# A change to a kernel

A Trainium2 kernel in Tile. Each change is traced through the code before it is run; then its result is given, and at the end why.

## The inputs

From the reference program:

~~~python
D_MODEL = 1024
BATCH = 1
SEQ = 512
DEPTH = 4
CHUNK = 64
QBLOCK = 128
ROPE_THETA = 10000.0
EPS = 1e-6
N_MIXERS = 3
N_A = (DEPTH + 2) // 3
N_B = (DEPTH + 1) // 3
N_C = DEPTH // 3
A_WIDTH = D_MODEL
CONV_WIDTH = 3
B_HEADS = 16
B_HEAD_DIM = 64
B_WIDTH = B_HEADS * B_HEAD_DIM
IDX_HEADS = 8
IDX_DIM = 64
IDX_ROPE_DIM = 32
TOPK_MAX = 256
B_IN_COLS = 4 * B_WIDTH + IDX_HEADS * IDX_DIM + IDX_DIM + IDX_HEADS
C_HEADS = 16
C_Q_LORA = 384
C_KV_LORA = 256
C_NOPE = 64
C_ROPE = 32
C_V = 64
C_QK = C_NOPE + C_ROPE
C_WIDTH = C_HEADS * C_V
C_IN_COLS = C_Q_LORA + C_KV_LORA + C_ROPE + C_WIDTH
DEPTH_2 = 1
CTX_LEN = 256
GRID_W = 64
NA_HEADS = 8
HEAD_DIM = 64
NA_WIDTH = NA_HEADS * HEAD_DIM
NA_WIN_ROWS = 8
NA_WIN_COLS = 16
GM_GROUPS = 8
GM_CHUNK = 128
GM_WIDTH = D_MODEL // 2
GM_GROUP_DIM = GM_WIDTH // GM_GROUPS
PEER_HEADS = 8
PEER_N_KEYS = 128
PEER_EXPERTS = PEER_N_KEYS * PEER_N_KEYS
PEER_TOPK = 16
PEER_QDIM = 256
PEER_HALF = PEER_QDIM // 2
PEER_BLOCK = 128
def setup_inputs(seed=0):
    out = dict(first_inputs(seed))
    for name, value in second_inputs(seed + 1).items():
        if name != "x":
            out[name + "_2"] = value
    return out
def setup_inputs(seed=0):
    import zlib
    import numpy as np
    out = dict(_drawn_inputs(seed))
    spreads = {}
    factors = {'a_conv_b': 2.838,
     'b_norm': 4.298,
     'b_q_norm': 8.0,
     'b_k_norm': 8.0,
     'c_norm': 8.0,
     'c_q_lat_norm': 8.0,
     'c_kv_lat_norm': 8.0,
     'c_q_norm': 8.0,
     'c_k_norm': 8.0,
     'ctx_2': 8.0,
     'c_ctx_2': 5.755,
     'ada_b_2': 4.896,
     'norm1_g_2': 28.963,
     'norm2_g_2': 200.0,
     'na_rpb_2': 200.0,
     'gm_ln_g_2': 200.0,
     'gm_bs_2': 64.0,
     'w_proj_a_2': 3.868,
     'final_g_2': 180.287,
     'peer_u_2': 2.773}
    for name, (base, spread) in spreads.items():
        noise = np.random.default_rng([zlib.crc32(name.encode()), seed]).standard_normal(out[name].shape)
        drawn = base * np.exp(spread * noise) if base else spread * noise
        out[name] = __import__('jax').numpy.asarray(drawn.astype(out[name].dtype))
    for name, factor in factors.items():
        out[name] = (out[name] * factor).astype(out[name].dtype)
    return out
~~~

## The kernel

This version passes the check below. Parts that the changes do not touch are left out, as marked.

~~~python
import itertools
import numpy as np
from contextlib import ExitStack, contextmanager
import concourse.bacc as bacc
import concourse.bass as bass
import concourse.tile as tile
from concourse import bass_utils, mybir
from concourse._compat import with_exitstack
F32 = mybir.dt.float32
F32R = mybir.dt.float32r
I32 = mybir.dt.int32
U32 = mybir.dt.uint32
AF = mybir.ActivationFunctionType
OP = mybir.AluOpType
AX = mybir.AxisListType
PSUM = bass.MemoryType.PSUM
D = 1024
KD = 8
S = 512
NT = 4
EPS = 1e-6
BIG = 1e30
AHEAD = 21
MORE = 12
EARLY = 4
CLOCK = (0.9, 2.5, 1.2)
SGB = 10
TD = 3
ND = TD * 128
BY_ACT = (2, 6)
S_AT = (1, 5)
CAND = [(a, 16 // (a + 1)) for a in range(8)]
class Stream:
    def __init__(self, nc, pools, units, ahead_load, ahead_split):
        self.nc, (self.raw, self.hi, self.lo) = nc, pools
        self.more = None
        self.units, self.pos, self.loaded, self.split = units, 0, 0, 0
        self.al, self.asp = ahead_load, ahead_split
        self.r, self.hl = {}, {}
    def pump(self):
        nc = self.nc
        while self.loaded < min(len(self.units), self.pos + self.al):
            key, ap = self.units[self.loaded]
            pool = self.more if self.more and self.loaded % 3 == 0 else self.raw
            t = pool.tile([128, ap.shape[1]], F32, name="wraw")
            nc.sync.dma_start(t, ap)
            self.r[self.loaded] = t
            self.loaded += 1
            self._split(self.pos + self.asp)
        self._split(self.pos + self.asp)
    def _split(self, upto):
        nc = self.nc
        while self.split < min(self.loaded, upto):
            t = self.r.pop(self.split)
            n = t.shape[1]
            h = self.hi.tile([128, n], F32R, name="whi")
            nc.scalar.activation(h, t, AF.Copy)
            l = self.lo.tile([128, n], F32R, name="wlo")
            nc.vector.tensor_tensor(l, t, h.bitcast(F32), OP.subtract)
            self.hl[self.split] = (h, l)
            self.split += 1
    def next(self, key):
        assert self.units[self.pos][0] == key, (self.units[self.pos][0], key)
        self.pos += 1
        self.pump()
        return self.hl.pop(self.pos - 1)
@with_exitstack
def program(ctx, tc, A, out, upto=99, dbg=None):
    nc = tc.nc
    V, SC, G, PE = nc.vector, nc.scalar, nc.gpsimd, nc.tensor
    dbg = dbg or {}
    const = ctx.enter_context(tc.tile_pool(name="const", bufs=1))
    bigp = ctx.enter_context(tc.tile_pool(name="big", bufs=5))
    wraw = ctx.enter_context(tc.tile_pool(name="wraw", bufs=2))
    whi = ctx.enter_context(tc.tile_pool(name="whi", bufs=4))
    wlo = ctx.enter_context(tc.tile_pool(name="wlo", bufs=4))
    sm = ctx.enter_context(tc.tile_pool(name="sm", bufs=2))
    w2 = ctx.enter_context(tc.tile_pool(name="w2", bufs=8))
    psp = {}
    @contextmanager
    def layer_pools(l):
        g = 2 if l in (1, 2) else 3
        with tc.tile_pool(name=f"g{l}", bufs=g, space=PSUM) as psp["g"], tc.tile_pool(name=f"a{l}", bufs=8 - g, space=PSUM) as psp["a"]:
            with tc.tile_pool(name=f"layer{l}", bufs=1) as lp:
                yield lp
    dram = ctx.enter_context(tc.tile_pool(name="dram", bufs=1, space=bass.MemoryType.DRAM))
    def big(shape, dt, name):
        return bigp.tile(shape, dt, name=name, tag="big")
    def bank(shape=(128, S), pool="a"):
        return psp[pool].tile(list(shape), F32, name="bank" + pool, tag="bank" + pool)
    def gbank():
        return bank(pool="g")
    def tmp(shape, dt=F32, name="w2"):
        return w2.tile(shape, dt, name=name, tag="w2")
    ldp = ctx.enter_context(tc.tile_pool(name="ld", bufs=2))
    def loaded(src, shape=(128, S), pool=None):
        t = pool.tile(list(shape), F32, name="z") if pool else ldp.tile(list(shape), F32, name="ld", tag="ld")
        nc.sync.dma_start(t, src)
        return t
    units = []
    def plan(name, order=None):
        a = A[name]
        n = a.shape[0]
        for i in (order if order is not None else range(n)):
            units.append(((name, i), a[i]))
    plan("a_in0")
# ... lines 107 to 133 left out
    for m in range(0, 16, 2):
        plan("p_wq", [m, m + 1])
        plan("p_keys", [m, m + 1])
        if m >= 16 - 2 * EARLY:
            plan("p_u", [m // 2 - 8 + EARLY])
    plan("p_u", list(range(EARLY, AHEAD + MORE)))
    for i in range(128):
        plan("p_v", [i])
        if MORE <= i < 128 - AHEAD:
            plan("p_u", [i + AHEAD])
    W = Stream(nc, (wraw, whi, wlo), units, 4, 2)
    gains = const.tile([128, 53], F32, name="gains")
# ... lines 146 to 152 left out
    ident = const.tile([128, 128], F32, name="ident")
    nc.sync.dma_start(ident, A["ident"])
    ones = const.tile([128, 1], F32, name="ones")
    V.memset(ones, 1.0)
    conv = const.tile([128, 2, 4, KD], F32, name="conv")
    nc.sync.dma_start(conv, A["conv"])
    W.al = 4
    accp = ctx.enter_context(tc.tile_pool(name="acc", bufs=1))
    def rsqrt(v, n, name):
        y = sm.tile([128, n], F32, name="rs_y" + name)
        t = sm.tile([128, n], F32, name="rs_t" + name)
        V.tensor_scalar(y.bitcast(I32), v.bitcast(I32), -0.5, 1597463007.0, OP.mult, OP.add)
        for _ in range(3):
            V.scalar_tensor_tensor(t, y, -0.5, v, OP.mult, OP.mult)
            V.tensor_tensor(t, t, y, OP.mult)
            V.scalar_tensor_tensor(y, t, 1.5, y, OP.add, OP.mult)
        return y
    class Normed:
        def __init__(self, gain, shift=None, n=S, tiles=None, sums=None):
            self.gain, self.shift, self.n, self.tiles, self.sums = gain, shift, n, tiles, sums
            self.src = {}
            if shift is None:
                self.alloc()
        def alloc(self):
            self.h, self.l = self.tiles or (big([128, KD, self.n], F32R, "XH"), big([128, KD, self.n], F32R, "XL"))
        def add(self, k, x):
# ... lines 179 to 184 left out
            if k == 0:
                self.acc = self.sums[0] if self.sums else accp.tile([128, self.n], F32, name="acc", tag="acc")
                SC.activation(self.acc, x, AF.Square)
            else:
                sq = tmp([128, self.n])
                SC.activation(sq, x, AF.Square)
                V.tensor_tensor(self.acc, self.acc, sq, OP.add)
        def form(self, k, ts=slice(None)):
            x = self.src[k][:, ts]
            a = tmp(x.shape)
            V.scalar_tensor_tensor(a, x, self.gain[:, k:k + 1], self.row[:, ts], OP.mult, OP.mult)
            b = self.shift[:, k:k + 1]
            SC.activation(self.h[:, k, ts], a, AF.Identity, bias=b)
            V.scalar_tensor_tensor(self.l[:, k, ts], a, b, self.h[:, k, ts].bitcast(F32), OP.add, OP.subtract)
        def finish(self, row=True):
# ... lines 200 to 203 left out
            v = sm.tile([128, nt], F32, name="nv")
            V.tensor_scalar(v, ps[:, :nt], 1.0 / D, EPS, OP.mult, OP.add)
            self.r = rsqrt(v, nt, "n")
            if row:
# ... lines 208 to 210 left out
                self.row = self.sums[1] if self.sums else accp.tile([128, self.n], F32, name="row", tag="acc")
                SC.activation(self.row, pr[:, :self.n], AF.Copy)
    def gemm_t(ps, w, xh, xl, kk, o=0, ks=None):
        h, l = w
        for k in ks or range(kk):
            a, b = (x[:, o + k * 128:o + (k + 1) * 128] for x in (h, l))
            PE.matmul(ps, a, xh[:, k, :], start=k == 0, stop=False)
            PE.matmul(ps, a, xl[:, k, :], start=False, stop=False)
            PE.matmul(ps, b, xh[:, k, :], start=False, stop=k == kk - 1)
    def gemm_pair(keys, nrm, mix):
        ws, ps = [W.next(k) for k in keys], [gbank() for _ in keys]
        for ks in [[k] for k in range(KD)] if mix else [range(KD)]:
            for a in range(2):
                gemm_t(ps[a], ws[a], nrm.h, nrm.l, KD, ks=ks)
        return ps
    def split(src, h, l, scale=None):
        SC.activation(h, src, AF.Copy)
        V.tensor_tensor(l, src, h.bitcast(F32), OP.subtract)
    def short_conv(j, nrm, after, lp, src, dst, side):
        U = [lp.tile([128, S + 2], F32, name=f"u{i}") for i in range(2)]
        for u in U:
            V.memset(u[:, 0:2], 0.0)
        OH = big([128, KD, S], F32R, "OH")
        OL = big([128, KD, S], F32R, "OL")
        for m in range(KD):
            ps = {}
            for i, part in enumerate(("z", "c", "h", "b")):
# ... lines 238 to 243 left out
                if m == 0 and i == 0:
                    nrm.finish(row=True)
                    r2 = lp.tile([128, S], F32, name="r2")
# ... lines 247 to 269 left out
        out_proj(f"a_out{j}", OH, OL, after, src, dst)
    def out_proj(name, oh, ol, after, src, dst, gate=None):
        for m in range(KD):
            w = W.next((name, m))
# ... lines 274 to 285 left out
    def gain(i):
        return gains[:, 8 * i:8 * i + 8]
    rows = const.tile([128, A["rows"].shape[1]], F32, name="rows")
    def row(name):
        o, n = ROWS[name]
        return rows[:, o:o + n]
    trig = const.tile([128, 2, NT, 48], F32, name="trig")
# ... lines 293 to 315 left out
    def rope_tables(lp, half, lo, g=None, scale=1.0, name="", tiles=None):
        c, s = tiles or (lp.tile([128, NT, 2 * half], F32, name=name + x) for x in "cs")
# ... lines 318 to 329 left out
    def rope(x, c, s, half, nh, out=None):
        n = nh * 2 * half
        a = tmp([128, nh, 2 * half])
        b = tmp([128, nh, 2 * half])
        V.tensor_tensor(a, x, c[:, None, :].to_broadcast([128, nh, 2 * half]), OP.mult)
        V.tensor_tensor(b[:, :, :half], x[:, :, half:], s[:, None, :half].to_broadcast([128, nh, half]), OP.mult)
        V.tensor_tensor(b[:, :, half:], x[:, :, :half], s[:, None, half:].to_broadcast([128, nh, half]), OP.mult)
        V.tensor_tensor(x if out is None else out, a, b, OP.add)
    def rope4(x, c, s, half, nh):
        n = 2 * half
        a = tmp([128, NT, nh, n])
        b = tmp([128, NT, nh, n])
        def bc(y):
            return y[:, :, None, :].to_broadcast([128, NT, nh, y.shape[2]])
        V.tensor_tensor(a, x, bc(c), OP.mult)
        V.tensor_tensor(b[:, :, :, :half], x[:, :, :, half:], bc(s[:, :, :half]), OP.mult)
        V.tensor_tensor(b[:, :, :, half:], x[:, :, :, :half], bc(s[:, :, half:]), OP.mult)
        V.tensor_tensor(x, a, b, OP.add)
    def gemm_n(keys, c, kqs, xh, xl, evac, nt=NT):
        us = [W.next(k) for k in keys]
        blocks = [(h[:, q * c:(q + 1) * c], l[:, q * c:(q + 1) * c]) for (h, l), n in zip(us, kqs) for q in range(n)]
        for t in range(nt):
            ps = gbank()[:, :c]
            for k, (wh, wl) in enumerate(blocks):
                a, b = (x[:, k, t * 128:(t + 1) * 128] for x in (xh, xl))
                PE.matmul(ps, a, wh, start=k == 0, stop=False)
                PE.matmul(ps, a, wl, start=False, stop=False)
                PE.matmul(ps, b, wh, start=False, stop=k == len(blocks) - 1)
            evac(t, ps)
    def gemm_m(key, n, xh, xl, scale, out):
# ... lines 360 to 371 left out
        for t in range(NT):
            out(t, p[:, t * n:(t + 1) * n])
    def pair_t(src):
        p = bank()
        for t in range(NT):
            PE.transpose(p[:, t * 128:(t + 1) * 128], src(t), ident)
        h, l = tmp([128, S], F32R), tmp([128, S], F32R)
        split(p, h, l)
        return h, l
    def dots(o, q, k, qs, ks):
        PE.matmul(o, q[0][qs], k[0][ks], start=True, stop=False)
        PE.matmul(o, q[0][qs], k[1][ks], start=False, stop=False)
        PE.matmul(o, q[1][qs], k[0][ks], start=False, stop=True)
    class Fixed:
        def __init__(self, pool, **tiles):
            self.pool, self.tiles = pool, {n: itertools.cycle(t) for n, t in tiles.items()}
        def tile(self, shape, dt, name, bufs):
            if name not in self.tiles:
                return self.pool.tile(shape, dt, name=name, bufs=bufs)
            return next(self.tiles[name])
    chunk_mask = const.tile([128, S], F32, name="chunk_mask")
    V.memset(chunk_mask, 0.0)
    V.memset(chunk_mask[0:64, S - 64:], BIG)
    def softmax(lg, mask, p, rs):
        mn = sm.tile([128, 1], F32, name="mn", bufs=8)
        V.tensor_tensor_reduce(p, lg, mask, 1.0, 0.0, OP.add, OP.max, mn)
        V.tensor_scalar(mn, mn, -1.0, None, OP.mult)
        SC.activation(p, p, AF.Exp, bias=mn, accum_out=rs)
    def scores(at, q, k, qs, f, masks, rs):
        banks = [bank() for _ in range(3)]
        lg = {3: banks[0], 2: banks[1][:, :384], 0: banks[1][:, 384:], 1: banks[2][:, :256]}
        P = {}
        mn = sm.tile([128, NT], F32, name="mn4")
        for t in lg:
            dots(lg[t], q, k, (qs, slice(t * 128, t * 128 + 128)), (qs, slice(0, 128 * (t + 1))))
        for t in lg:
            P[t] = at.tile([128, 128 * (t + 1)], F32, name=f"p{t}", bufs=2)
# ... lines 409 to 413 left out
    def values(at, po, P, vh, vl):
        todo = []
        for n, blocks in enumerate(((0,), (1, 3), (2,), ())):
            if blocks:
# ... lines 418 to 424 left out
                h, l = (at.tile([128, at_], F32R, name=f"{x}{n}", bufs=2) for x in "hl")
# ... lines 426 to 434 left out
    def attention(at, lp, parts, v, sz, masks, OH, OL, hook):
        P, rs, y = {}, {}, {}
        def first(m, a):
            if a == 0:
                rs[m] = sm.tile([128, 2, NT], F32, name="rs")
            P[m, a] = scores(at, *ops.pop((m, a)), masks, rs[m][:, a])
        def second(m, a):
            if a == 0:
                y[m] = lp.tile([128, S], F32, name="y")
# ... lines 444 to 463 left out
    def spare_of(OH, OL):
        def at(g):
            return [x[:, 6 - g % 2 * 2:8 - g % 2 * 2].rearrange("p a (t d) -> p (a t) d", d=256) for x in (OH, OL)]
        return at
    def sums_inverse(rs):
        V.reciprocal(rs, rs)
        w = tmp([128, NT, 2, 64])
        V.tensor_copy(w, rs.rearrange("p a t -> p t a")[:, :, :, None].to_broadcast([128, NT, 2, 64]))
        p = bank()
        for t in range(NT):
            PE.transpose(p[:, t * 128:(t + 1) * 128], w[:, t].rearrange("p a d -> p (a d)"), ident)
        return p
    def gates_out(name, nrm):
        sz = dram.tile([KD, 128, S], F32, name=name)
        for m in range(KD):
            w = W.next((name, m))
            ps = gbank()
            gemm_t(ps, w, nrm.h, nrm.l, KD)
            z = tmp([128, S])
            V.tensor_tensor(z, ps, nrm.row, OP.mult)
            SC.activation(z, z, AF.Silu)
            nc.sync.dma_start(sz[m], z)
        return sz
    def dsa(nrm, after, lp, src, dst):
        cq, sq_ = rope_tables(lp, 32, 0, row("b_q"), -0.125, "rq")
        ck, sk = rope_tables(lp, 32, 0, row("b_k"), 1.0, "rk")
        QS = big([128, 4096], F32, "QS")
        QI = QS[:, :2048].rearrange("p (t d) -> p t d", t=NT)
        ci, si = rope_tables(lp, 16, 32, tiles=[QS[:, o:o + 128].rearrange("p (t d) -> p t d", t=NT) for o in (3744, 3872)])
        KI = QS[:, 2048:2048 + 544].rearrange("p (t d) -> p t d", t=NT)
        nrm.finish()
        def ev_qi(c):
            def evac(t, ps):
                x = QI[:, t, c * 256:(c + 1) * 256]
                SC.activation(x, ps, AF.Copy, scale=nrm.r[:, t:t + 1])
                x = x.rearrange("p (h d) -> p h d", d=64)[:, :, :32]
                rope(x, ci[:, t], si[:, t], 16, 4)
            return evac
        def ev_ki(t, ps):
            SC.activation(KI[:, t, 64:], ps, AF.Copy, scale=nrm.r[:, t:t + 1])
            rope(KI[:, t, None, 64:96], ci[:, t], si[:, t], 16, 1)
            V.tensor_copy(KI[:, t, :64], KI[:, t, 64:128])
# ... lines 506 to 508 left out
        wi = lp.tile([128, NT, 8], F32, name="wi")
# ... lines 510 to 527 left out
        def topk(t):
            n = 128 * (t + 1)
            x = score[t]
            V.memset(x[0:64, n - 64:n], -3.0e38)
            for _ in range(16):
                m8 = sm.tile([128, 8], F32, name="m8")
                V.max(m8, x)
                V.match_replace(x, m8, x, -3.2e38)
            V.tensor_scalar(x, x, -3.1e38, BIG, OP.is_gt, OP.mult)
            masks[t] = x
        def project(s_):
            qk = []
            for j, (name, c, s) in enumerate((("q2", cq, sq_), ("k2", ck, sk))):
                ss = sm.tile([128, NT, 4], F32, name=f"ss{j}")
                x4 = lp.tile([128, NT, 256], F32, name=name, bufs=2)
                def evac(t, ps):
                    q2 = tmp([128, 4, 64])
                    SC.activation(x4[:, t], ps, AF.Copy, scale=nrm.r[:, t:t + 1])
                    SC.activation(q2.rearrange("p h d -> p (h d)"), ps, AF.Square, scale=nrm.r[:, t:t + 1])
                    V.tensor_reduce(ss[:, t], q2, AX.X, OP.add)
# ... lines 548 to 550 left out
            v = spare(s_) if s_ < 3 else [lp.tile([128, NT, 256], F32R, name=f"v{x}") for x in "hl"]
            def evac(t, ps):
                SC.activation(v[0][:, t], ps, AF.Copy, scale=nrm.r[:, t:t + 1])
                V.scalar_tensor_tensor(v[1][:, t], ps, nrm.r[:, t:t + 1], v[0][:, t].bitcast(F32), OP.mult, OP.subtract)
            gemm_n([("b_in", (8 + s_) * 2 + u) for u in range(2)], 256, (4, 4), nrm.h, nrm.l, evac)
            rq = sm.tile([128, 2, 4, NT], F32, name="rq", bufs=3)
            done[s_] = qk[0][0], qk[1][0], v, rq
            for i in range(2):
                for j, (x4, ss, c, s) in enumerate(qk):
                    h2 = slice(2 * i, 2 * i + 2)
                    x = x4.rearrange("p t (h d) -> p t h d", d=64)[:, :, h2]
                    rms = sm.tile([128, NT, 2], F32, name="rms")
# ... lines 563 to 573 left out
        def parts(m, a):
            s_, i = divmod(m, 2)
            if a == 0:
                q, k = done[s_][:2]
                ds = slice(128 * i, 128 * i + 128)
                cur[m] = pair_t(lambda t: q[:, t, ds]), pair_t(lambda t: k[:, t, ds])
            return (*cur[m], slice(64 * a, 64 * a + 64), done[s_][3][:, :, 2 * i + a])
        def hook(n):
            if n in (2, 6):
                step[0] = project((n + 6) // 4)
            next(step[0], None)
        step = [iter(())]
        done = {}
        at = Fixed(lp, p3=[QS[:, :512], QS[:, 512:1024]], p2=[QS[:, 1024:1408], QS[:, 1408:1792]],
                   p1=[QS[:, 1792:2048], QS[:, 2048:2304]], p0=[QS[:, 2304:2432], QS[:, 2432:2560]])
        sz = gates_out("b_z", nrm)
        OH = big([128, KD, S], F32R, "OH")
        OL = big([128, KD, S], F32R, "OL")
# ... lines 592 to 601 left out
    def mla(nrm, after, lp, src, dst):
        C1, C2 = (big([128, 8, S], F32R, n) for n in ("CH", "CL"))
        CH, CL = C1[:, :5], C2[:, :5]
        cq, sq_ = rope_tables(lp, 16, 32, row("c_q")[:, 64:], -float(np.float32(96 ** -0.5)), "mq")
        ck, sk = rope_tables(lp, 16, 32, row("c_k")[:, 64:], 1.0, "mk")
        qg, gg = (lp.tile([96, 1], F32, name=n) for n in ("qg", "gg"))
# ... lines 608 to 611 left out
        fac = lp.tile([128, 2, NT], F32, name="fac")
# ... lines 613 to 631 left out
        v8 = sm.tile([128, 2, NT], F32, name="v8")
        r2 = sm.tile([128, NT], F32, name="r2x")
# ... lines 634 to 639 left out
        KR = lp.tile([128, NT, 32], F32, name="KR")
        kr2 = lp.tile([128, NT], F32, name="kr2")
        def ev_kr(t, ps):
            SC.activation(KR[:, t], ps, AF.Copy, scale=nrm.r[:, t:t + 1])
            q2 = sm.tile([128, 32], F32, name="krq")
            SC.activation(q2, KR[:, t], AF.Square, accum_out=kr2[:, t:t + 1])
            rope(KR[:, t, None, :], ck[:, t], sk[:, t], 16, 1)
        gemm_m(("c_kr", 0), 32, nrm.h, nrm.l, nrm.r, ev_kr)
        def project(g):
            qk = QK[:, :3072] if g % 2 else lp.tile([128, 3072], F32, name="mqk")
            qk = qk.rearrange("p (a t h d) -> p a t h d", a=2, t=NT, h=4)
            Q, K = qk[:, 0], qk[:, 1]
            v = spare(g) if g < 3 else [x[:, 0:2].rearrange("p a (t d) -> p (a t) d", d=256) for x in (CH, CL)]
            ss = sm.tile([128, 2, NT, 4], F32, name="ssm")
            def ev_q(t, ps):
                q2 = tmp([128, 4, 96])
                SC.activation(Q[:, t].rearrange("p h d -> p (h d)"), ps, AF.Copy, scale=fac[:, 0, t:t + 1])
                SC.activation(q2.rearrange("p h d -> p (h d)"), ps, AF.Square, scale=fac[:, 0, t:t + 1])
                V.tensor_reduce(ss[:, 0, t], q2, AX.X, OP.add)
            gemm_n([("c_uqa", g), ("c_uqb", g)], 384, (2, 1), CH[:, 0:3], CL[:, 0:3], ev_q)
            yield
            def ev_kv(t, ps):
                f = fac[:, 1, t:t + 1]
                ps = ps.rearrange("p (h d) -> p h d", d=128)
                q2 = tmp([128, 4, 64])
                SC.activation(q2, ps[:, :, :64], AF.Square, scale=f)
                V.tensor_reduce(ss[:, 1, t], q2, AX.X, OP.add)
                V.tensor_scalar(ss[:, 1, t], ss[:, 1, t], kr2[:, t:t + 1], None, OP.add)
                SC.activation(K[:, t, :, :64], ps[:, :, :64], AF.Copy, scale=f)
                vh, vl = (x[:, t].rearrange("p (h d) -> p h d", d=64) for x in v)
                SC.activation(vh, ps[:, :, 64:], AF.Copy, scale=f)
                V.scalar_tensor_tensor(vl, ps[:, :, 64:], f, vh.bitcast(F32), OP.mult, OP.subtract)
            gemm_n([("c_ukv", g)], 512, (2,), CH[:, 3:5], CL[:, 3:5], ev_kv)
            rq = sm.tile([128, 2, 4, NT], F32, name="rq", bufs=3)
# ... lines 674 to 682 left out
                def rb(a, n):
                    return r[:, a, :, h2, None].to_broadcast([128, NT, 2, n])
# ... lines 685 to 689 left out
        def parts(m, a):
            g, i = divmod(m, 2)
            out = []
            for j, x in enumerate(done[g][:2]):
# ... lines 694 to 696 left out
                h, l = (lp.tile([128, S], F32R, name="qk", bufs=8) for _ in range(2))
# ... lines 698 to 704 left out
        def hook(n):
            if n in (-2, 2, 6):
                step[0] = project((n + 6) // 4)
            next(step[0], None)
# ... lines 709 to 711 left out
        QK = big([128, 4096], F32, "QK")
        at = Fixed(lp, p3=[QK[:, 3072:3584], QK[:, 3584:]], h2=[C1[:, 5, :256], C1[:, 6, :256]], l2=[C1[:, 5, 256:], C1[:, 6, 256:]],
                   h0=[C1[:, 7], C2[:, 5]], l0=[C2[:, 6], C2[:, 7]])
        sz = gates_out("c_z", nrm)
        OH = big([128, KD, S], F32R, "OH")
        OL = big([128, KD, S], F32R, "OL")
# ... lines 718 to 722 left out
    ada = const.tile([128, 6, KD], F32, name="ada")
    adac = const.tile([128, 2, KD], F32, name="adac")
    def conditions(n):
        cbs = big([128, 2, D], F32, "cbs")
        for i, c in enumerate(("c", "c_ctx")[:n]):
            nc.sync.dma_start(cbs[:, i], A[c].to_broadcast([128, D]))
            SC.activation(cbs[:, i], cbs[:, i], AF.Silu)
        return cbs
    def ada_part(lp, n):
        w = lp.tile([128, D], F32, name="adaw", bufs=2)
        nc.sync.dma_start(w, A["ada_w"][n])
        c, k = divmod(n, KD)
        if c < 2:
            half = sm.tile([128, 2], F32, name="half")
# ... lines 737 to 749 left out
    adab = const.tile([128, 6, KD], F32, name="adab")
    nc.sync.dma_start(adab, A["ada_b"])
    modg = const.tile([128, 3, KD], F32, name="modg")
    hc = []
    def ctx_norm():
        raw = big([128, KD + 2, 256], F32, "ctx")
        nc.sync.dma_start(raw[:, :KD], A["ctxT"])
        HC = big([128, 2, KD, 256], F32R, "HC")
        n = Normed(modg[:, 1], adac[:, 0], 256, (HC[:, 0], HC[:, 1]), (raw[:, KD], raw[:, KD + 1]))
        n.alloc()
        for k in range(KD):
            n.add(k, raw[:, k, :])
        n.finish()
        for k in range(KD):
            n.form(k)
        return n
    def second(nrm, after, lp, src, dst):
        def ctx_keys(w):
            pc = gbank()
            gemm_t(pc[:, :256], w, hc[0].h, hc[0].l, KD)
            CK = lp.tile([128, 2, 256], F32R, name="nck", bufs=NT)
            split(pc[:, :256], CK[:, 0], CK[:, 1])
            return CK
        def ctx_values(w):
            pc = gbank()
            gemm_t(pc[:, :256], w, hc[0].h, hc[0].l, KD)
            vt = tmp([128, 256])
            SC.activation(vt, pc[:, :256], AF.Copy)
            p = bank()
            for b in range(2):
                PE.transpose(p[:, b * 128:(b + 1) * 128], vt[:, b * 128:(b + 1) * 128], ident)
            CV = lp.tile([128, 2, 256], F32R, name="ncv", bufs=NT)
            split(p[:, :256], CV[:, 0], CV[:, 1])
            return CV
# ... lines 784 to 791 left out
        bs = sm.tile([128, 8], F32, name="gbs")
        nc.sync.dma_start(bs, A["gm_bs"])
        lng = loaded(A["gm_ln"].to_broadcast([128, 512]))
        UV = big([128, 2, NT, 512], F32, "UV")
        stats = sm.tile([128, NT, 2, 6], F32, name="bn", bufs=1)
        def ev_u(c):
            def evac(t, ps):
                SC.activation(UV[:, 0, t, c * 256:(c + 1) * 256], ps, AF.Gelu_apprx_tanh)
            return evac
        def ev_v(c):
            def evac(t, ps):
                v = UV[:, 1, t, c * 256:(c + 1) * 256]
                SC.activation(v, ps, AF.Gelu_apprx_tanh)
                V.bn_stats(stats[:, t, c], v)
                if c:
                    v = UV[:, 1, t]
                    mv = sm.tile([128, 2], F32, name="mv")
                    V.bn_aggr(mv, stats[:, t])
                    V.tensor_scalar(mv[:, 1:2], mv[:, 1:2], EPS, None, OP.add)
                    r = rsqrt(mv[:, 1:2], 1, "b")
                    V.tensor_scalar(v, v, mv[:, 0:1], r, OP.subtract, OP.mult)
                    V.tensor_tensor(v, v, lng, OP.mult)
# ... lines 814 to 816 left out
        def cols_first(ps):
            return ps.rearrange("p (r c) -> p c r", c=64)
# ... lines 819 to 840 left out
        YS = {1: big([128, 2, NT, S], F32R, "YB")}
        def project(m):
            KK, VV, QQ = (lp.tile([128, 2, S], F32R, name=n, bufs=2) for n in ("kk", "vv", "qq"))
# ... lines 844 to 871 left out
        bias = [lp.tile([128, S], F32, name=f"bias{i}") for i in range(2)]
# ... lines 873 to 876 left out
        def first(m, a):
            QQ, KK, _, CK, _ = done[m]
            hd = 2 * m + a
            pp = slice(64 * a, 64 * a + 64)
            if a == 0:
                rs[m] = sm.tile([128, 2, NT], F32, name="rs")
            P[m, a] = []
            for cb in range(NT):
# ... lines 885 to 887 left out
                lg = bank()
                qs = (pp, slice(cb * 128, cb * 128 + 128))
                dots(lg[:, :256], QQ, CK, qs, (pp, slice(0, 256)))
                if cb < 3:
                    dots(lg[:, 256:], QQ, KK, qs, (pp, slice(cb * 128, cb * 128 + 256)))
                else:
                    dots(lg[:, 256:384], QQ, KK, qs, (pp, slice(384, 512)))
                    dots(lg[:, 384:], QQ, KK, qs, (pp, slice(0, 128)))
                p = tmp([128, S]) if a else lp.tile([128, S], F32, name="np", bufs=4)
                softmax(lg, bt, p, rs[m][:, a, cb:cb + 1])
                P[m, a].append(p)
        def second_(m, a):
            _, _, VV, _, CV = done[m]
            pp = slice(64 * a, 64 * a + 64)
            ph = P.pop((m, a))
            if a == 0:
                y[m] = tmp([128, S])
            po = bank()
            todo = []
            for j in range(5):
# ... lines 908 to 925 left out
                if j:
                    jj, use, h, l = todo.pop(0)
                    for n, (vv, b, o, c) in enumerate(use):
                        vh, vl = (x[:, b * 128:(b + 1) * 128] for x in vv)
                        o, c = slice(*o), slice(*c)
                        PE.matmul(po[:, o], vh, h[:, c], start=jj == 0, stop=False)
                        PE.matmul(po[:, o], vh, l[:, c], start=False, stop=False)
                        PE.matmul(po[:, o], vl, h[:, c], start=False, stop=jj == 3 and n == len(use) - 1)
            SC.activation(y[m][pp], po[pp], AF.Copy)
            if a:
                y_ = y.pop(m)
                V.tensor_tensor(y_, y_, sums_inverse(rs.pop(m)), OP.mult)
                split(y_.rearrange("p (c r) -> p c r", r=8), cols_first(YS[0][:, 0, m]), cols_first(YS[0][:, 1, m]))
        for _ in project(0):
# ... lines 940 to 953 left out
        sg = dram.tile([2, KD, 128, S], F32, name="sg")
# ... lines 955 to 961 left out
        MH = big([128, KD, S], F32R, "MH")
        ML = big([128, KD, S], F32R, "ML")
        for m in range(KD):
# ... lines 965 to 973 left out
            split(t_[0], MH[:, m], ML[:, m])
        out_proj("w_out", MH, ML, after, src, dst, gate=ada[:, 2])
    def peer(nrm, lp):
        W.more = lp
# ... lines 978 to 981 left out
        x4 = dram.tile([NT, 128, D], F32, name="x4")
        gsp = dram.tile([32, 128, ND // 32, 128], F32, name="gsp")
        identr = lp.tile([128, 128], F32R, name="identr")
        V.tensor_copy(identr, ident)
        iota = lp.tile([128, 128], F32, name="iota")
        nc.sync.dma_start(iota, A["iota"].to_broadcast([128, 128]))
        sgb = big([128, SGB, ND], F32, "sgb")
        sg = {}
        sgd = dram.tile([MORE, 128, ND], F32, name="sgd")
        def sg_tile(i):
            return sgb[:, i % AHEAD] if i % AHEAD < SGB else lp.tile([128, ND], F32, name="sg", bufs=AHEAD - SGB)
        def gr_tile():
            return lp.tile([128, 4 * ND], F32, name="gr", bufs=2)
        def s_part(zero=0.0):
            i = len(sg)
            w = W.next(("p_u", i))
            ps = bank([128, ND])
            gemm_t(ps, w, nrm.h[:, :, :ND], nrm.l[:, :, :ND], KD)
            wait = AHEAD <= i < AHEAD + MORE
            sg[i] = gr_tile()[:, :ND] if wait else sg_tile(i)
            SC.activation(sg[i], ps, AF.Gelu_apprx_tanh, bias=zero)
            if wait:
                SC.dma_start(sgd[i - AHEAD], sg[i])
        vi = lp.tile([128, 2, NT, 8, 2, 16], F32, name="vi", tag="vi")
        val, ix = vi[:, 0], vi[:, 1].bitcast(U32)
        for m in range(16):
            if m % 2 == 0:
# ... lines 1009 to 1014 left out
            for t in range(NT):
                ts = slice(t * 128, t * 128 + 128)
                PE.matmul(sc[:, t], qh[:, ts], kh, start=True, stop=False)
                PE.matmul(sc[:, t], qh[:, ts], kl, start=False, stop=False)
# ... lines 1019 to 1021 left out
            for t in range(NT):
                v, n = val[:, t, m // 2, m % 2], ix[:, t, m // 2, m % 2]
                V.max(v[:, :8], x[:, t])
                V.max_index(n[:, :8], v[:, :8], x[:, t])
                V.match_replace(x[:, t], v[:, :8], x[:, t], -3.0e38)
                V.max(v[:, 8:], x[:, t])
                V.max_index(n[:, 8:], v[:, 8:], x[:, t])
            if m % 2 and m >= 16 - 2 * EARLY:
                s_part()
        idx = lp.tile([128, 128], I32, name="idx")
        gate = lp.tile([128, 128], F32, name="gate")
        ei = lp.tile([128, 128], I32, name="ei")
        cs, cm, ce = (lp.tile([128, 8, 56], F32, name=f"cand{i}") for i in range(3))
        for x, pad in ((cs, -3.3e38), (ce, 0.0)):
            V.memset(x[:, :, 50:], pad)
        rk = lp.tile([128, 8, 56], U32, name="rk")
        bs, be = (lp.tile([128, 8, 16], F32, name=f"best{i}") for i in range(2))
        def choose(t):
            g = gate if t >= TD else lp.tile([128, 128], F32, name="g", tag="g")
            def candidates():
                ixf = tmp([128, 8, 2, 16])
                V.tensor_copy(ixf, ix[:, t])
                V.tensor_scalar(ixf[:, :, 0], ixf[:, :, 0], 128.0, 15.0 * 16384 + 1, OP.mult, OP.add)
                for src, o in ((val[:, t], cs), (ixf, ce)):
                    at = 0
                    for a, n in CAND:
                        V.tensor_tensor(o[:, :, at:at + n], src[:, :, 0, a:a + 1].to_broadcast([128, 8, n]), src[:, :, 1, :n], OP.add)
                        at += n
                    V.tensor_tensor(o[:, :, at:at + 8], src[:, :, 0, 8:], src[:, :, 1, 0:1].to_broadcast([128, 8, 8]), OP.add)
            def pick(h):
                V.max(bs[:, h, :8], cs[:, h])
                V.match_replace(cm[:, h], bs[:, h, :8], cs[:, h], -3.2e38)
                V.max(bs[:, h, 8:], cm[:, h])
                V.match_replace(cm[:, h], bs[:, h, 8:], cm[:, h], -3.2e38)
                for c in range(0, 56, 8):
                    V.max_index(rk[:, h, c:c + 8], cs[:, h, c:c + 8], bs[:, h])
            def weigh():
                gv = g.rearrange("p (h k) -> p h k", k=16)
                V.tensor_tensor(gv, bs, bs[:, :, 0:1].to_broadcast([128, 8, 16]), OP.subtract)
                SC.activation(g, g, AF.Exp)
                z = lp.tile([128, 8], F32, name="gz")
                V.tensor_reduce(z, gv, AX.X, OP.add)
                V.reciprocal(z, z)
                V.tensor_tensor(gv, gv, z[:, :, None].to_broadcast([128, 8, 16]), OP.mult)
            def keys():
                V.scalar_tensor_tensor(rk.bitcast(F32), rk, -16384.0, ce, OP.mult, OP.add)
                V.scalar_tensor_tensor(cm, cm, -3.2e38, rk.bitcast(F32), OP.is_equal, OP.mult)
            def order(h):
                V.max(be[:, h, :8], cm[:, h])
                V.match_replace(cm[:, h], be[:, h, :8], cm[:, h], -1.0)
                V.max(be[:, h, 8:], cm[:, h])
            def ids():
                V.tensor_scalar(ei, be.rearrange("p h k -> p (h k)"), -1.0, None, OP.add)
            def each(f):
                return [lambda h=h: f(h) for h in range(8)]
            return g, [candidates] + each(pick) + [keys, weigh] + each(order) + [ids]
        def residual(t):
            for a in range(2):
                xn = tmp([128, 512])
                p = bank([128, 512])
                for k in range(4):
                    PE.transpose(p[:, k * 128:(k + 1) * 128], nrm.src[4 * a + k][:, t * 128:(t + 1) * 128], ident)
                SC.activation(xn, p, AF.Copy)
                SC.dma_start(x4[t, :, a * 512:(a + 1) * 512], xn)
        def columns(g):
            nf = tmp([128, 2, 128])
            ni = tmp([128, 2, 128], I32)
            V.tensor_scalar(ni[:, 0], ei, 7, 127, OP.logical_shift_right, OP.bitwise_and)
            V.tensor_scalar(ni[:, 1], ei, 127, None, OP.bitwise_and)
            V.tensor_copy(nf, ni)
            p = bank([128, 3, 128])
            for a, x in enumerate((nf[:, 1], g, nf[:, 0])):
                PE.transpose(p[:, a], x, ident)
            T = hn.rearrange("p (a c x) -> p a c x", a=2, c=4)[:, next(turn)]
            SC.activation(T[:, :3], p, AF.Copy)
            SC.activation(T[:, 3], p[:, 1], AF.Copy, scale=-1.0)
            cols.append(T)
        def one_hots(t, T, steps):
            for q in range(4):
                st = big([128, 128, 32], F32, "stage")
                for r in range(8):
                    t0 = q * 32 + r * 4
                    oj, oi = tmp([128, 4, 128]), tmp([128, 4, 128])
                    many = iota[:, None, :].to_broadcast([128, 4, 128])
                    def each(c):
                        return T[:, c, t0:t0 + 4, None].to_broadcast([128, 4, 128])
                    if r in BY_ACT:
                        V.tensor_tensor(oj, many, each(0), OP.is_equal)
                        for a in range(4):
                            w, i, nw = (T[:, c, t0 + a:t0 + a + 1] for c in (1, 2, 3))
                            SC.activation(oi[:, a], iota, AF.Abs, scale=-1.0, bias=i)
                            SC.activation(oi[:, a], oi[:, a], AF.Relu, scale=nw, bias=w)
                    else:
                        for a in range(4):
                            j, w = (T[:, c, t0 + a:t0 + a + 1] for c in range(2))
                            V.tensor_scalar(oj[:, a], iota, j, w, OP.is_equal, OP.mult)
                        V.tensor_tensor(oi, many, each(2), OP.is_equal)
                    ps = bank([128, 4, 128])
                    for a in range(4):
                        PE.matmul(ps[:, a], oj[:, a], oi[:, a], start=True, stop=True)
                    SC.activation(st[:, :, r * 4:r * 4 + 4].rearrange("p i t -> p t i"), ps, AF.Copy)
                    if steps and r:
                        steps.pop(0)()
                    if len(sg) < AHEAD + MORE - 3 and r in S_AT:
                        s_part()
                SC.dma_start(gsp[:, :, 4 * t + q].rearrange("c p x -> p c x"), st.rearrange("p (c i) t -> p c (i t)", i=4))
            for f in steps:
                f()
        g, steps = choose(0)
        for n, f in enumerate(steps):
            f()
            if n % 3 == 0 and n < 12:
# ... lines 1134 to 1136 left out
        hn = lp.tile([128, D], F32, name="hn")
        cols, turn = [], itertools.cycle((0, 1))
        columns(g)
        for t in range(TD):
            steps = []
            if t < TD - 1:
                g, steps = choose(t + 1)
                steps.append(lambda: columns(g))
            one_hots(t, cols.pop(), steps)
        while len(sg) < AHEAD + MORE:
            s_part()
        _, steps = choose(TD)
        for a in range(2):
            p = bank([128, 512])
# ... lines 1151 to 1155 left out
        act = lp.tile([128, 128], F32, name="act")
        def fetch(n, u):
            rows = A["p_urows"] if n < 128 else A["p_v"].rearrange("a b d -> (a b) d")
            G.indirect_dma_start(out=u, out_offset=None, in_=rows,
                                 in_offset=bass.IndirectOffsetOnAxis(ap=idx[:, n % 128:n % 128 + 1], axis=0))
        def consume(n, u):
            a = act[:, n % 128:n % 128 + 1]
            if n < 128:
                V.tensor_tensor_reduce(u, u, hn, 1.0, 0.0, OP.mult, OP.add, a)
                if n == 127:
                    SC.activation(act, act, AF.Gelu_apprx_tanh)
                    V.tensor_tensor(act, act, gate, OP.mult)
            elif n == 128:
                V.tensor_scalar(ysum, u, a, None, OP.mult)
            else:
                V.scalar_tensor_tensor(ysum, u, a, ysum, OP.mult, OP.add)
        po = [[gbank() if b + 2 * a < 3 else bank() for b in range(2)] for a in range(TD)]
        def value_part(a, i, wh, wl, w):
            for b in range(2):
                ts, ds = slice(a * 128, a * 128 + 128), slice(b * 512, b * 512 + 512)
                PE.matmul(po[a][b], wh[:, ts], w[0][:, ds], start=i == 0, stop=False)
                PE.matmul(po[a][b], wh[:, ts], w[1][:, ds], start=False, stop=False)
                PE.matmul(po[a][b], wl[:, ts], w[0][:, ds], start=False, stop=i == 127)
        def last_rows():
            rw = big([128, 2, D], F32, "rw")
            nc.sync.dma_start(rw[:, 1], A["final_g"].to_broadcast([128, D]))
            for a in range(2):
                p = bank([128, 512])
                for k in range(4):
                    PE.transpose(p[:, k * 128:(k + 1) * 128], ada[:, 5, 4 * a + k:4 * a + k + 1].to_broadcast([128, 128]), ident)
                SC.activation(rw[:, 0, a * 512:(a + 1) * 512], p, AF.Copy)
            return rw
        def final(t):
            y = big([128, 2, D], F32, "y")
            nc.sync.dma_start(y[:, 0], x4[t])
            for b in range(2):
                ds = slice(b * 512, b * 512 + 512)
                src = po[t][b] if t < TD else ysum[:, ds]
                V.tensor_tensor(y[:, 1, ds], src, rw[:, 0, ds], OP.mult)
            V.tensor_tensor(y[:, 0], y[:, 0], y[:, 1], OP.add)
            ss = sm.tile([128, 1], F32, name="fs")
# ... lines 1197 to 1201 left out
        step, held, fetched = 0, [], []
        clock = np.cumsum([CLOCK[(i >= MORE) + (i >= 128 - AHEAD)] for i in range(128)])
        for i in range(128):
            if i % 4 == 0:
# ... lines 1206 to 1222 left out
            if i < 125:
                for a in range(TD):
                    value_part(a, i, wh, wl, w)
            else:
# ... lines 1227 to 1229 left out
            if steps:
                for f in steps[:3]:
                    f()
                steps = steps[3:]
                if not steps:
                    start = clock[i]
                    V.tensor_scalar(idx, ei, 16383, None, OP.bitwise_and)
                    ysum = lp.tile([128, D], F32, name="ysum", tag="vi")
            else:
# ... lines 1239 to 1243 left out
        assert step == 256 and not fetched
        final(TD)
        for a in range(TD):
            for x in held:
                value_part(a, *x)
            final(a)
    def conv_layer(j):
        def layer(nrm, after, lp, src, dst):
            def side(u):
                if u == 2:
                    ada_part.cb = conditions(2 - j)
                elif u == 3 and j == 0:
                    angles()
                elif u >= 4 and 28 * j + u - 4 < min(28 + 28 * j, 48):
                    ada_part(lp, 28 * j + u - 4)
                if u == 32 and j:
                    hc.append(ctx_norm())
            short_conv(j, nrm, after, lp, src, dst, side)
        return layer
    xd = {0: A["xT"]}
    for l in (1, 2, 3, 4):
        xd[l] = dram.tile([128, KD, S], F32, name=f"xd{l}")
# ... lines 1266 to 1271 left out
        after = Normed(gain(l + 1)) if l < 3 else None
# ... lines 1273 to 1288 left out
def rope_inv():
    return np.concatenate([(10000.0 ** (-np.arange(h, dtype=np.float64) / h)).astype(np.float32) for h in (32, 16)])
# ... lines 1291 to 1305 left out
PIF = float(np.nextafter(np.float32(np.pi), np.float32(0)))
ROWS = {}
def prepare(i):
    f = {k: np.asarray(v) for k, v in i.items()}
    def cols(v):
        return np.ascontiguousarray(v.reshape(-1, 128).T)
    def stat(w, kk=8, ms=1):
        k, n = w.shape
        return np.ascontiguousarray(w.reshape(kk, 128, n // (128 * ms), ms, 128).transpose(2, 1, 3, 0, 4)).reshape(
            n // (128 * ms), 128, ms * kk * 128)
    A = {}
# ... lines 1317 to 1331 left out
    def mov(w, c, kq):
        k, n = w.shape
        return np.ascontiguousarray(w.reshape(k // (128 * kq), kq, 128, n // c, c).transpose(3, 0, 2, 1, 4)).reshape(
            -1, 128, kq * c)
# ... lines 1336 to 1377 left out
def kernel(**inputs):
    arrays = prepare(inputs)
    nc = bacc.Bacc("TRN2", target_bir_lowering=False, num_devices=1)
    aps = {
        n: nc.dram_tensor(f"in_{n}_dram", a.shape, mybir.dt.from_np(a.dtype), kind="ExternalInput").ap()
        for n, a in arrays.items()
    }
    out = nc.dram_tensor("out_0_dram", (1, S, D), F32, kind="ExternalOutput").ap()
# ... lines 1386 to 1391 left out
~~~

## The check

Each version is built for the chip and then run in the instruction-level simulator with its race detector on. The run must end, and the outputs must be finite and agree with the reference within bounds. A version can fail by a data race, a semaphore race, a deadlock, NaN or inf, wrong values, a read of memory that it has not written, or a refusal by the build. The simulator fills memory that was never written with NaN and refuses most reads of bytes that still belong to an earlier tile. Tile gives a tile its slot at its first write; tiles of one tag take their slots in the order in which the code first writes them, while other ready work may be reordered; a deadlock over slots is found when the kernel is built.

## Change 1, to the kernel above

~~~diff
--- before.py
+++ after.py
@@ -22,13 +22,13 @@
 BIG = 1e30
 AHEAD = 21
 MORE = 12
-EARLY = 4
-CLOCK = (0.9, 2.5, 1.2)
+EARLY = 2
+CLOCK = (1.0, 2.5, 0.8)
 SGB = 10
 TD = 3
 ND = TD * 128
 BY_ACT = (2, 6)
-S_AT = (1, 5)
+S_AT = (1, 4, 7)
 CAND = [(a, 16 // (a + 1)) for a in range(8)]
 class Stream:
     def __init__(self, nc, pools, units, ahead_load, ahead_split):
@@ -1004,6 +1004,56 @@
                 SC.dma_start(sgd[i - AHEAD], sg[i])
         vi = lp.tile([128, 2, NT, 8, 2, 16], F32, name="vi", tag="vi")
         val, ix = vi[:, 0], vi[:, 1].bitcast(U32)
+        idx = lp.tile([128, 128], I32, name="idx")
+        gate = lp.tile([128, 128], F32, name="gate")
+        ei = lp.tile([128, 128], I32, name="ei")
+        cs, cm, ce = (lp.tile([128, 8, 56], F32, name=f"cand{i}") for i in range(3))
+        for x, pad in ((cs, -3.3e38), (ce, 0.0)):
+            V.memset(x[:, :, 50:], pad)
+        rk = lp.tile([128, 8, 56], U32, name="rk")
+        bs, be = (lp.tile([128, 8, 16], F32, name=f"best{i}") for i in range(2))
+        def choose(t, part=8):
+            g = gate if t >= TD else lp.tile([128, 128], F32, name="g", tag="g")
+            def candidates(h0):
+                hs = slice(h0, h0 + part)
+                ixf = tmp([128, part, 2, 16])
+                V.tensor_copy(ixf, ix[:, t, hs])
+                V.tensor_scalar(ixf[:, :, 0], ixf[:, :, 0], 128.0, 15.0 * 16384 + 1, OP.mult, OP.add)
+                for src, o in ((val[:, t, hs], cs[:, hs]), (ixf, ce[:, hs])):
+                    at = 0
+                    for a, n in CAND:
+                        V.tensor_tensor(o[:, :, at:at + n], src[:, :, 0, a:a + 1].to_broadcast([128, part, n]), src[:, :, 1, :n], OP.add)
+                        at += n
+                    V.tensor_tensor(o[:, :, at:at + 8], src[:, :, 0, 8:], src[:, :, 1, 0:1].to_broadcast([128, part, 8]), OP.add)
+            def pick(h):
+                V.max(bs[:, h, :8], cs[:, h])
+                V.match_replace(cm[:, h], bs[:, h, :8], cs[:, h], -3.2e38)
+                V.max(bs[:, h, 8:], cm[:, h])
+                V.match_replace(cm[:, h], bs[:, h, 8:], cm[:, h], -3.2e38)
+                for c in range(0, 56, 8):
+                    V.max_index(rk[:, h, c:c + 8], cs[:, h, c:c + 8], bs[:, h])
+            def weigh():
+                gv = g.rearrange("p (h k) -> p h k", k=16)
+                V.tensor_tensor(gv, bs, bs[:, :, 0:1].to_broadcast([128, 8, 16]), OP.subtract)
+                SC.activation(g, g, AF.Exp)
+                z = lp.tile([128, 8], F32, name="gz")
+                V.tensor_reduce(z, gv, AX.X, OP.add)
+                V.reciprocal(z, z)
+                V.tensor_tensor(gv, gv, z[:, :, None].to_broadcast([128, 8, 16]), OP.mult)
+            def keys():
+                V.scalar_tensor_tensor(rk.bitcast(F32), rk, -16384.0, ce, OP.mult, OP.add)
+                V.scalar_tensor_tensor(cm, cm, -3.2e38, rk.bitcast(F32), OP.is_equal, OP.mult)
+            def order(h):
+                V.max(be[:, h, :8], cm[:, h])
+                V.match_replace(cm[:, h], be[:, h, :8], cm[:, h], -1.0)
+                V.max(be[:, h, 8:], cm[:, h])
+            def ids():
+                V.tensor_scalar(ei, be.rearrange("p h k -> p (h k)"), -1.0, None, OP.add)
+            def each(f, hs=range(8)):
+                return [lambda h=h: f(h) for h in hs]
+            picks = [f for h in range(0, 8, part) for f in each(candidates, [h]) + each(pick, range(h, h + part))]
+            return g, picks + [keys, weigh] + each(order) + [ids]
+        g, steps = choose(0, 4)
         for m in range(16):
             if m % 2 == 0:
                 q = gemm_pair([("p_wq", m + a) for a in range(2)], nrm, m == 0)
@@ -1028,53 +1078,8 @@
                 V.max_index(n[:, 8:], v[:, 8:], x[:, t])
             if m % 2 and m >= 16 - 2 * EARLY:
                 s_part()
-        idx = lp.tile([128, 128], I32, name="idx")
-        gate = lp.tile([128, 128], F32, name="gate")
-        ei = lp.tile([128, 128], I32, name="ei")
-        cs, cm, ce = (lp.tile([128, 8, 56], F32, name=f"cand{i}") for i in range(3))
-        for x, pad in ((cs, -3.3e38), (ce, 0.0)):
-            V.memset(x[:, :, 50:], pad)
-        rk = lp.tile([128, 8, 56], U32, name="rk")
-        bs, be = (lp.tile([128, 8, 16], F32, name=f"best{i}") for i in range(2))
-        def choose(t):
-            g = gate if t >= TD else lp.tile([128, 128], F32, name="g", tag="g")
-            def candidates():
-                ixf = tmp([128, 8, 2, 16])
-                V.tensor_copy(ixf, ix[:, t])
-                V.tensor_scalar(ixf[:, :, 0], ixf[:, :, 0], 128.0, 15.0 * 16384 + 1, OP.mult, OP.add)
-                for src, o in ((val[:, t], cs), (ixf, ce)):
-                    at = 0
-                    for a, n in CAND:
-                        V.tensor_tensor(o[:, :, at:at + n], src[:, :, 0, a:a + 1].to_broadcast([128, 8, n]), src[:, :, 1, :n], OP.add)
-                        at += n
-                    V.tensor_tensor(o[:, :, at:at + 8], src[:, :, 0, 8:], src[:, :, 1, 0:1].to_broadcast([128, 8, 8]), OP.add)
-            def pick(h):
-                V.max(bs[:, h, :8], cs[:, h])
-                V.match_replace(cm[:, h], bs[:, h, :8], cs[:, h], -3.2e38)
-                V.max(bs[:, h, 8:], cm[:, h])
-                V.match_replace(cm[:, h], bs[:, h, 8:], cm[:, h], -3.2e38)
-                for c in range(0, 56, 8):
-                    V.max_index(rk[:, h, c:c + 8], cs[:, h, c:c + 8], bs[:, h])
-            def weigh():
-                gv = g.rearrange("p (h k) -> p h k", k=16)
-                V.tensor_tensor(gv, bs, bs[:, :, 0:1].to_broadcast([128, 8, 16]), OP.subtract)
-                SC.activation(g, g, AF.Exp)
-                z = lp.tile([128, 8], F32, name="gz")
-                V.tensor_reduce(z, gv, AX.X, OP.add)
-                V.reciprocal(z, z)
-                V.tensor_tensor(gv, gv, z[:, :, None].to_broadcast([128, 8, 16]), OP.mult)
-            def keys():
-                V.scalar_tensor_tensor(rk.bitcast(F32), rk, -16384.0, ce, OP.mult, OP.add)
-                V.scalar_tensor_tensor(cm, cm, -3.2e38, rk.bitcast(F32), OP.is_equal, OP.mult)
-            def order(h):
-                V.max(be[:, h, :8], cm[:, h])
-                V.match_replace(cm[:, h], be[:, h, :8], cm[:, h], -1.0)
-                V.max(be[:, h, 8:], cm[:, h])
-            def ids():
-                V.tensor_scalar(ei, be.rearrange("p h k -> p (h k)"), -1.0, None, OP.add)
-            def each(f):
-                return [lambda h=h: f(h) for h in range(8)]
-            return g, [candidates] + each(pick) + [keys, weigh] + each(order) + [ids]
+            if 8 <= m < 15:
+                steps.pop(0)()
         def residual(t):
             for a in range(2):
                 xn = tmp([128, 512])
@@ -1127,7 +1132,6 @@
                 SC.dma_start(gsp[:, :, 4 * t + q].rearrange("c p x -> p c x"), st.rearrange("p (c i) t -> p c (i t)", i=4))
             for f in steps:
                 f()
-        g, steps = choose(0)
         for n, f in enumerate(steps):
             f()
             if n % 3 == 0 and n < 12:
~~~

### Trace

1. The diff, hunk by hunk.
 - Constants: `EARLY` 4 to 2, `CLOCK` to `(1.0, 2.5, 0.8)`, `S_AT` to `(1, 4, 7)`. These touch the unit plan, the number of `s_part` calls per phase and the pace of the gather steps.
 - In `peer`, the tiles `idx, gate, ei, cs, cm, ce, rk, bs, be`, their two memsets and `choose` move above the `for m in range(16)` loop. `choose` gains `part=8`. `candidates` takes `h0` and works on heads `h0:h0+part` of `val`, `ix`, `cs`, `ce`. The list becomes `picks + [keys, weigh] + each(order) + [ids]`. `g, steps = choose(0, 4)` now stands before the loop.
 - At the end of the loop body: `if 8 <= m < 15: steps.pop(0)()`. The old definitions go.
 - The later `g, steps = choose(0)` goes. The loop over `steps` now runs what is left.

2. The unit plan. With `EARLY = 2`, `if m >= 16 - 2 * EARLY` holds for m = 12 and 14, and `m // 2 - 8 + EARLY` gives 0 and 1. Then `plan("p_u", list(range(EARLY, AHEAD + MORE)))` gives 2 to 32. On the consumer side, `if m % 2 and m >= 16 - 2 * EARLY` calls `s_part` at m = 13 and 15, which take units 0 and 1 after the two `p_wq` and two `p_keys` of their pair. The order of keys matches what `Stream.next` asserts.

3. The `sg` slots. `s_part` counts `i = len(sg)`: 0 to 20 go to `sg_tile(i)` (10 in `sgb`, 11 in tag `sg` with `bufs=AHEAD - SGB` = 11), and 21 to 32 to `gr_tile` with a copy out to `sgd`. `one_hots` now has 3 chances in each of 4 blocks for each of 3 tiles, 36 in all, guarded by `len(sg) < AHEAD + MORE - 3`, so 30 is the ceiling. `while len(sg) < AHEAD + MORE` makes up the rest to 33. Is a slot or unit overrun? No: the total is 33 in either version and the order of `i` is the same.

4. `CLOCK`. Its index is `(i >= MORE) + (i >= 128 - AHEAD)`: 12 units of 1.0, 95 of 2.5 and 21 of 0.8, a sum of 266.3 where it was 273.5. The lines that use `clock` to fire `fetch` and `consume` are mostly left out (1206 to 1222, 1239 to 1243), so `assert step == 256 and not fetched` cannot be followed to its end.

5. The moved tiles. They are single-slot tiles of `lp` with unchanged shapes; `cs` and `ce` have columns 50 to 55 filled by the memsets before any step, and `g` (tag `g`) is first written in `weigh`, which comes later in the list. Their total bytes do not change. Nothing else writes these names inside the m loop in printed lines.

6. Contents of `steps` for `choose(0, 4)`. `picks = [f for h in range(0, 8, part) for f in each(candidates, [h]) + each(pick, range(h, h + part))]` gives, by index:
 - 0: `candidates(0)`; 1 to 4: `pick(0)` to `pick(3)`;
 - 5: `candidates(4)`; 6 to 9: `pick(4)` to `pick(7)`.
 Then `keys`, `weigh`, eight `order`, `ids`: 21 in total. The lambda binds `h=h`, so no late binding arises.

7. When each pops. `8 <= m < 15` holds for m = 8 to 14, seven pops:
 - m=8: `candidates(0)`; m=9 to 12: `pick(0)` to `pick(3)`;
 - m=13: `candidates(4)`; m=14: `pick(4)`.
 The other 14 run after the loop, where `n % 3 == 0 and n < 12` still meets n = 0, 3, 6, 9.

8. First question: does `candidates(0)` at m = 8 find its inputs? It reads `val[:, 0, 0:4]` and `ix[:, 0, 0:4]`. The writers are `v, n = val[:, t, m // 2, m % 2], ix[:, t, m // 2, m % 2]` followed by `V.max` and `V.max_index`. Heads 0 to 3 are filled in trips m = 0 to 7, both halves. The pop sits after trip 8's own writes. All inputs are there, and the picks 0 to 3 read only `cs[:, h]` rows of that half.

9. Second question: does `candidates(4)` at m = 13 find its inputs? `hs = slice(4, 8)`, so `V.tensor_copy(ixf, ix[:, t, hs])` reads heads 4, 5, 6 and 7 of `ix` at t = 0, halves 0 and 1. Writers: head 4 at m = 8, 9; head 5 at m = 10, 11; head 6 at m = 12, 13; head 7 at m = 14 and 15. At the pop in trip 13 the code has issued head 6, half 1 just above, but nothing for head 7. The 32 words of `ix[:, 0, 7]`, and likewise `val[:, 0, 7]`, are unwritten at this point.

10. Could scheduling rescue it by letting the writes of m = 14, 15 come first? The dependency is recorded in program order: the read of head 7 precedes its writes, so the later `V.max` into those bytes becomes a write after a read and waits. Both are on VectorE as well. The read therefore occurs before the writes on every schedule.

11. Does anything else fill `vi` beforehand? `vi = lp.tile([128, 2, NT, 8, 2, 16], ...)` has no memset in the printed lines; the only printed writers are the `V.max` and `V.max_index` calls of the m loop. The left-out lines 1009 to 1014 start with the even-m projection and 1019 to 1021 produce `x`; neither has a visible reason to write `vi`. The bytes are either filler or leftovers of an earlier layer's pool, since `lp` is opened per layer. Either way the first faulty access is the `tensor_copy` of `ix`, which then converts the words and, after it, the additions on `val` for head 7.

12. Would the result be repaired later? `candidates` for heads 4 to 7 runs once; `cs[:, 7]` and `ce[:, 7]` keep what was computed from those bytes, and `pick(7)` after the loop uses them. So even if the read were tolerated, token tile 0 would have NaN or wrong experts for head 7.

13. The other calls. `choose(t + 1)` and `choose(TD)` use `part=8`, with one `candidates(0)` over all heads after the loop, where every head is written. `steps.append(lambda: columns(g))` is unchanged. The fault lies in the split call alone.

14. Weighing. The unit plan, slot counts and moved tiles close; the gather pacing rests partly on unseen lines. The read of head 7 by `candidates(4)` one trip too early is certain on every schedule and precedes every later consequence. The forecast is a refusal at a read of memory not yet written or still bearing an earlier tile's data, with NaN or wrong values only as the follow-on if it went unnoticed.

Verdict before the run: it reads memory that it has not written, or goes out of bounds (chance of passing: 3 in 100).

### Result

The version read memory that it had not written, or went out of bounds.

~~~text
RuntimeError: Attempt to read data for sbuf tensor vi_14773 (id: 1968) accessed memory that's potentially conflicting with
  - nck_11257 (line 770, id: 1561)
~~~

## Trying a fix

Step 9 holds this fault: the refused read of `vi_14773` (id 1968) is `candidates(4)` taking head 7 at m = 13, where the bytes still belong to `nck_11257` (line 770, id 1561). The repair must hold that step until after m = 15; ending the pops at m = 12 does so.

~~~diff
--- before.py
+++ after.py
@@ -1079,5 +1079,5 @@
             if m % 2 and m >= 16 - 2 * EARLY:
                 s_part()
-            if 8 <= m < 15:
+            if 8 <= m < 13:
                 steps.pop(0)()
         def residual(t):
~~~

The five pops at m = 8 to 12 run `candidates(0)` and `pick(0)` to `pick(3)`, whose heads are complete after m = 7. The other 16 steps follow the loop, with all heads written and n = 0, 3, 6, 9 still reached. No tile is added. The remaining risk is the new `CLOCK` against `assert step == 256 and not fetched`, paced by lines left out, and the new `S_AT`; both look likely to hold. Chance of passing: 88 in 100.

The patched version passed the check.

The run confirms that the patched order passes with the new `CLOCK`, `S_AT` and `EARLY`; the patched version was not run on a chip. The patch cures the fault. It gives up two of the seven pops in the loop, which leaves 16 steps after it. The forecast's word on the gather pacing was a guess at left-out lines, and the pass bears it out only for this check.

## Why change 1 failed

In Tile, a read must follow in program order the writes that produce the values it needs; the rule comes from the code and the check. Before the change `choose(0)` ran wholly after the loop that fills `val` and `ix`, which protected these lines. A chip would be harmed: head 7's candidates for tile 0 are formed from leftover bytes and never formed again (not run).

The trace in hindsight. No step that decides the verdict needs a new outcome, but two details do. Step 14's "one trip too early" should be two: head 7 is complete only in trip m = 15, and the pop is in trip m = 13. In step 12, `pick(7)` reads `cs[:, 7]` but not `ce[:, 7]`, which `keys` reads. Step 9 decided it, on the pop order of step 7; step 10 rightly rules out a rescue by reordering. The result settles step 11's doubt, "either filler or leftovers of an earlier layer's pool": it was leftovers. Step 11 also rested partly on left-out lines. Step 4 left the gather pacing open on left-out lines; the patched version keeps the new `CLOCK`, so it passes this check there.

To carry over. When steps of a later phase are popped one by one inside the loop that produces their inputs, number each step with its trip and compare every index it reads, the last head included, with the trip that writes it.
